# A change to a kernel

A Trainium2 kernel in Tile. Each change is traced through the code before it is run; then its result is given, and at the end why.

## The inputs

From the reference program:

~~~python
D_MODEL = 1024
BATCH = 1
SEQ = 1024
DEPTH = 1
RWKV_HEADS = 8
RWKV_HEAD_DIM = 64
RWKV_WIDTH = RWKV_HEADS * RWKV_HEAD_DIM
DECAY_LORA = 64
AAA_LORA = 64
GATE_LORA = 160
RWKV_SIZES = (RWKV_WIDTH, RWKV_WIDTH, RWKV_WIDTH, DECAY_LORA, AAA_LORA, GATE_LORA)
RWKV_COLS = sum(RWKV_SIZES)
RWKV_GN_EPS = 64e-5
LRU_WIDTH = 512
LRU_BLOCKS = 8
LRU_BLOCK_DIM = LRU_WIDTH // LRU_BLOCKS
CONV_WIDTH = 4
LRU_C = 8.0
ATTN_HEAD_DIM = 64
DILATION_PAIRS = ((128, 1), (512, 4), (2048, 16))
N_GROUPS = len(DILATION_PAIRS)
HEADS_PER_GROUP = 4
ATTN_HEADS = N_GROUPS * HEADS_PER_GROUP
ATTN_WIDTH = ATTN_HEADS * ATTN_HEAD_DIM
ATTN_OUT_WIDTH = HEADS_PER_GROUP * ATTN_HEAD_DIM
BLK = 128
N_BUCKETS = 32
MAX_DISTANCE = 2048
NEG_INF = -1e30
N_BRANCHES = 3
D_FF = 4 * D_MODEL
RMS_EPS = 1e-6
IN_SIZES = (RWKV_COLS, LRU_WIDTH, LRU_WIDTH, ATTN_WIDTH, ATTN_WIDTH, ATTN_WIDTH, N_BRANCHES * D_MODEL)
D_IN = sum(IN_SIZES)
kernel_name = 'hybrid_rwkv7_rglru_dilated_attn_block'
~~~

The reference program's inputs, by name, type and shape:

~~~text
x: float32 [1, 1024, 1024]
rel_bias: float32 [32, 12]
norm_mix_g: float32 [1, 1024]
w_in: float32 [1, 1024, 8224]
rwkv_mu: float32 [1, 1824]
rwkv_w0: float32 [1, 512]
rwkv_w_up: float32 [1, 64, 512]
rwkv_a0: float32 [1, 512]
rwkv_a_up: float32 [1, 64, 512]
rwkv_g_up: float32 [1, 160, 512]
rwkv_k_k: float32 [1, 512]
rwkv_k_a: float32 [1, 512]
rwkv_r_k: float32 [1, 8, 64]
rwkv_ln_g: float32 [1, 512]
rwkv_ln_b: float32 [1, 512]
proj_a: float32 [1, 512, 1024]
conv_w: float32 [1, 4, 512]
conv_b: float32 [1, 512]
lru_wa: float32 [1, 8, 64, 64]
lru_ba: float32 [1, 512]
lru_wx: float32 [1, 8, 64, 64]
lru_bx: float32 [1, 512]
lru_lambda: float32 [1, 512]
proj_b: float32 [1, 512, 1024]
q_norm_g: float32 [1, 64]
k_norm_g: float32 [1, 64]
proj_c: float32 [1, 256, 1024]
w_out: float32 [1, 1024, 1024]
norm_mlp_g: float32 [1, 1024]
mlp_up: float32 [1, 1024, 4096]
mlp_down: float32 [1, 4096, 1024]
~~~

## The kernel

This version passes the check below. Parts that the changes do not touch are left out, as marked.

~~~python
import math
from contextlib import ExitStack, nullcontext
import numpy as np
import concourse.bass as bass
import concourse.tile as tile
from concourse import mybir
from concourse._compat import with_exitstack
F32 = mybir.dt.float32
F32R = mybir.dt.float32r
AF = mybir.ActivationFunctionType
ALU = mybir.AluOpType
AX = mybir.AxisListType
PSUM = bass.MemoryType.PSUM
DRAM = bass.MemoryType.DRAM
P = 128
T = 1024
D = 1024
KT = D // P
H = 512
DFF = 4096
RW = 512
LW = 512
KAPPA = math.exp(-0.5)
GN_EPS = 64e-5
RMS_EPS = 1e-6
NEG = -1e30
C_R, C_K, C_V, C_W, C_G = 0, 512, 1024, 1536, 1664
C_BX, C_BY, C_Q, C_KK, C_VV, C_Z = 1824, 2336, 2848, 3616, 4384, 5152
DILS = (1, 4, 8)
C_R_COLS = 320
N_BUCKETS = 32
MAX_DISTANCE = 2048
EW = 384
def _bucket(d):
    me = N_BUCKETS // 2
    d = np.maximum(d, 0)
    large = me + (
        np.log(np.maximum(d, 1).astype(np.float32) / np.float32(me))
        / np.float32(math.log(MAX_DISTANCE / me))
        * np.float32(N_BUCKETS - me)
    ).astype(np.int32)
    large = np.minimum(large, N_BUCKETS - 1)
    return np.where(d < me, d, large)
def shape_consts():
# ... lines 45 to 60 left out
    for gi, dil in enumerate(DILS):
        valid = (rel >= 0) & (rel <= 128) if gi < 2 else (rel >= 0) & (rel < 128) & (rel % 2 == 0)
        oh = np.zeros((33, EW), np.float32)
        bk = _bucket(np.maximum(rel, 0) * dil)
# ... lines 65 to 67 left out
    return g, r, a
PAR_ROWS = {}
def _par_layout():
    n = na = 0
    for name, cnt in (
        ("ng", 8), ("cw", 16), ("cb", 4), ("ba", 4), ("bx", 4), ("lam", 4), (None, 0),
        ("mur", 4), ("muk", 4), ("muv", 4), ("muw", 1), ("mug", 2), ("w0", 4), ("a0", 4), ("kk", 4), ("ka", 4),
        ("rk", 4), ("lng", 4), ("lnb", 4), ("qg", 1), ("kg", 1), ("mg", 8),
    ):
        if name is None:
            na = n
            continue
        PAR_ROWS[name] = n
        n += cnt
    return na, n
N_PAR_A, N_PAR = _par_layout()
def inv_sqrt(nc, dst, src, scale, eps, v, y, t):
    V = nc.vector
    V.tensor_scalar(v, src, scale, eps, ALU.mult, ALU.add)
    nc.scalar.activation(y, v, AF.Sqrt)
    V.reciprocal(y, y)
    V.tensor_tensor(t, y, y, ALU.mult)
    V.tensor_tensor(t, t, v, ALU.mult)
    V.tensor_scalar(t, t, -0.5, 1.5, ALU.mult, ALU.add)
    V.tensor_tensor(dst, y, t, ALU.mult)
def spread(S, dst, src):
    for h in range(2):
        s = src(h)
        n = dst.shape[1]
        S.dma_start(dst[64 * h : 64 * h + 64, :], bass.AP(tensor=s.tensor, offset=s.offset, ap=[[0, 64], [1, n]]))
@with_exitstack
def hybrid_block(ctx, tc, io, out, dbg=None):
    nc = tc.nc
    V, A, G, S, PE = nc.vector, nc.scalar, nc.gpsimd, nc.sync, nc.tensor
    dbg = dbg or {}
    cp = ctx.enter_context(tc.tile_pool(name="cp", bufs=1))
    wp = ctx.enter_context(tc.tile_pool(name="wp", bufs=1))
    dr = ctx.enter_context(tc.tile_pool(name="dr", bufs=1, space=DRAM))
    pg = ctx.enter_context(tc.tile_pool(name="pg", bufs=2, space=PSUM))
    pw = ctx.enter_context(tc.tile_pool(name="pw", bufs=1, space=PSUM))
    def psum(tag, bufs, name):
        return pw.tile([P, 512], F32, tag=tag, name=name, bufs=bufs)
    ya_d = dr.tile([RW, T], F32, name="ya_d")
    yb_d = dr.tile([LW, T], F32, name="yb_d")
    yc_d = dr.tile([P, T], F32, name="yc_d")
    eb_d = dr.tile([3, 12, EW], F32, name="eb_d")
    bias_d = dr.tile([3, 4, P, EW], F32, name="bias_d")
    ss_d = dr.tile([3, 8, T], F32, name="ss_d")
    rk_d = dr.tile([3, 64, P], F32, name="rk_d")
    cw_d = dr.tile([2, 3, 16, P], F32, name="cw_d")
    v_d = dr.tile([3, 8, P, 256], F32, name="v_d")
    qk_d = dr.tile([3, 2, 2, P, T], F32, name="qk_d")
    io = dict(io)
    io["st_d"] = dr.tile([3, 2, 32, P], F32, name="st_d")
    io["mg_d"] = [dr.tile([KT, P, T], F32, name=f"mg{b}_d") for b in range(2)]
    hpool = tc.tile_pool(name="hT", bufs=1)
    hp = hpool.__enter__()
    hh_t = hp.tile([P, KT, T], F32R, name="hh")
    hl_t = hp.tile([P, KT, T], F32R, name="hl")
    n1 = tc.tile_pool(name="n1", bufs=2)
    np1 = n1.__enter__()
    x2d = io["x"][0]
    xts = []
    def load_x(i):
        xts.append(np1.tile([P, D], F32, tag="xt", name=f"xt{i}", bufs=KT))
        S.dma_start(xts[i], x2d[i * P : (i + 1) * P, :])
    load_x(0)
    cg = cp.tile([P, 258], F32, name="cg")
    S.dma_start(cg, io["c_g"])
    for i in range(1, 4):
        load_x(i)
    ident, ones_blk, headsel = cg[:, 0:128], cg[:, 128:256], cg[:, 256:258]
    par = cp.tile([P, N_PAR], F32, name="par")
    der = cp.tile([P, 64], F32, name="der")
    sst = cp.tile([P, 3, 2, 2, 2, 8], F32, name="sst")
    V.memset(der[:, 63:64], 1.0)
    A.activation(der[:, 63:64], der[:, 63:64], AF.Sqrt)
    rows = lambda ap: ap.rearrange("o (r c) -> (o r) c", c=P)
    def load_pars(name, n0, n1, srcs, engine):
        stg = np1.tile([n1 - n0, P], F32, name=f"stg_{name}")
        V.memset(stg, 0.0)
        for key, off, ap in srcs:
            r0 = PAR_ROWS[key] - n0
            engine.dma_start(stg[r0 : r0 + ap.shape[0], off : off + ap.shape[1]], ap)
        def finish():
            pps = pg.tile([P, 512], F32, tag="g", name=f"pps_{name}")
            PE.transpose(pps[:, : n1 - n0], stg, ident[: n1 - n0, : n1 - n0])
            V.tensor_copy(par[:, n0:n1], pps[:, : n1 - n0])
        return finish
    mu = io["rwkv_mu"]
    load_pars("n", 0, 8, [("ng", 0, rows(io["norm_mix_g"]))], A)()
    lru_pars = load_pars("a", 8, N_PAR_A, [(k, 0, rows(io[n])) for k, n in (
        ("cb", "conv_b"), ("ba", "lru_ba"), ("bx", "lru_bx"), ("lam", "lru_lambda"))]
        + [("cw", 0, io["conv_w"].rearrange("o j (r c) -> (o j r) c", c=P))], G)
    def pc(key, i=0, n=P):
        return par[0:n, PAR_ROWS[key] + i : PAR_ROWS[key] + i + 1]
    def prange(key, n):
        return par[:, PAR_ROWS[key] : PAR_ROWS[key] + n]
    def omu(i, n=P):
        return der[0:n, i : i + 1]
    def tiny_rsqrt(pool, dst, src, scale, eps, shape, nm, bufs=2):
        tmp = [pool.tile(shape, F32, tag=f"rs_{t}", name=f"rs{t}_{nm}", bufs=bufs) for t in "vyt"]
        inv_sqrt(nc, dst, src, scale, eps, *tmp)
    def load_w(src, shape, nm):
        raw = wp.tile(shape, F32, tag="wraw", name=f"wr_{nm}", bufs=2)
        S.dma_start(raw, src)
        hi = wp.tile(shape, F32R, tag="whi", name=f"wh_{nm}", bufs=3)
        lo = wp.tile(shape, F32R, tag="wlo", name=f"wl_{nm}", bufs=3)
        A.copy(hi, raw)
        G.tensor_tensor(lo, raw, hi, ALU.subtract)
        return hi, lo
    def mm3(ps, pairs, first=True, last=True):
        n = len(pairs)
        for i, (lh, ll, rh, rl) in enumerate(pairs):
            PE.matmul(ps, lh, rh, start=first and i == 0, stop=False)
            PE.matmul(ps, lh, rl, start=False, stop=False)
            PE.matmul(ps, ll, rh, start=False, stop=last and i == n - 1)
    def load_cols(w2d, c0, n, nm):
        return load_w(w2d[:, c0 : c0 + n].rearrange("(k p) c -> p k c", p=P), [P, KT, n], nm)
    def gemm_pieces(w2d, c0, n, hh, hl, nm, evac, w=None):
        hi, lo = w or load_cols(w2d, c0, n, nm)
        for hf in range(2):
            ps = pg.tile([P, 512], F32, tag="g", name=f"g_{nm}_{hf}")
            mm3(ps[:n, :], [(hi[:, k, :], lo[:, k, :], hh[hf][:, k, :], hl[hf][:, k, :]) for k in range(KT)])
            evac(ps, hf)
            yield
    def norm_tile(pool, xt, nm, bufs=2):
        xn = pool.tile([P, D], F32, tag="nxn", name=f"xn_{nm}", bufs=bufs)
        ss = pool.tile([P, 1], F32, tag="nss", name=f"ss_{nm}", bufs=2)
        rs = pool.tile([P, 1], F32, tag="nrs", name=f"rs_{nm}", bufs=2)
        A.activation(xn, xt, AF.Square, accum_out=ss)
        tiny_rsqrt(pool, rs, ss, 1.0 / D, RMS_EPS, [P, 1], nm)
        V.tensor_scalar(xn, xt, rs, None, ALU.mult)
        return xn
    def norm_split(xns, gkey, hh, hl, ks, nm):
        for k in ks:
            ps = psum("w", 2, f"nt_{nm}{k}")
            for i in range(4):
                PE.transpose(ps[:, i * P : (i + 1) * P], xns[i][:, k * P : (k + 1) * P], ident)
            gcol = pc(gkey, k)
            last = A.activation(hh[:, k, :], ps, AF.Copy, scale=gcol)
            V.scalar_tensor_tensor(hl[:, k, :], ps, gcol, hh[:, k, :], ALU.mult, ALU.subtract)
        return last
    w_in = io["w_in"][0]
    hh, hl = ([t[:, :, hf * H : hf * H + H] for hf in range(2)] for t in (hh_t, hl_t))
    pieces = lambda c0, n, nm, evac, w=None: gemm_pieces(w_in, c0, n, hh, hl, nm, evac, w)
    gemm = lambda *args: [None for _ in pieces(*args)]
    def norm_half(hf):
        xns = [norm_tile(np1, xts[i], f"m{i}", 4) for i in range(4 * hf, 4 * hf + 4)]
        return norm_split(xns, "ng", hh[hf], hl[hf], range(KT), f"m{hf}")
    w0 = {(0, x): load_cols(w_in, c, P, f"w0{x}") for x, c in enumerate((C_BX, C_BY))}
    for i in range(4, KT):
        load_x(i)
    norm_half(0)
    def late_pars():
        load_pars("b", N_PAR_A, N_PAR, [("mur", 0, rows(mu[:, 0:1664])), ("mug", 0, mu[:, 1664:1824].rearrange("o (r c) -> (o r) c", c=80))]
            + [(k, 0, rows(io[n])) for k, n in (
                ("w0", "rwkv_w0"), ("a0", "rwkv_a0"), ("kk", "rwkv_k_k"), ("ka", "rwkv_k_a"), ("lng", "rwkv_ln_g"), ("lnb", "rwkv_ln_b"), ("mg", "norm_mlp_g"))]
            + [("rk", 0, io["rwkv_r_k"].rearrange("o (r h) c -> (o r) (h c)", h=2))]
            + [(k, o, io[n]) for k, n in (("qg", "q_norm_g"), ("kg", "k_norm_g")) for o in (0, 64)], S)()
        V.tensor_scalar(der[:, 0:15], prange("mur", 15), -1.0, 1.0, ALU.mult, ALU.add)
        V.tensor_scalar(der[:, 15:19], prange("kk", 4), -1.0, None, ALU.mult)
        V.tensor_scalar(der[:, 19:23], prange("ka", 4), -1.0, 1.0, ALU.mult, ALU.add)
        V.scalar_tensor_tensor(der[:, 23:24], pc("qg"), 0.125, pc("kg"), ALU.mult, ALU.mult)
        for j, key in enumerate(("w0", "a0", "ka", "kk")):
            V.tensor_scalar(der[:, 24 + 4 * j : 28 + 4 * j], prange(key, 4), 0.5, None, ALU.mult)
    if "no_lru" not in dbg:
        lru(tc, io, dbg, pieces, psum, pc, der, yb_d, lambda: norm_half(1), w0, lru_pars)
        bias_tiles(tc, io, psum, eb_d, bias_d)
    else:
        norm_half(1)
        lru_pars()
        bias_tiles(tc, io, psum, eb_d, bias_d)
    late_pars()
    if "hT" in dbg:
        S.dma_start(dbg["hT"][0], hh_t.bitcast(F32))
        S.dma_start(dbg["hT"][1], hl_t.bitcast(F32))
    n1.__exit__(None, None, None)
    with tc.tile_pool(name="vp", bufs=1) as vp:
        values = attn_values(tc, io, hh_t, hl_t, load_w, mm3, pg, vp, v_d)
        qks = attn_qk(tc, pieces, vp, pg, qk_d, cg, sst, ss_d, rk_d)
        if "no_rwkv" not in dbg:
            rwkv(tc, io, dbg, gemm, pieces, psum, pc, omu, der, cg, ya_d, tiny_rsqrt, values, qks)
        for f in (values, qks):
            for _ in f:
                pass
    ths, yc, pws = {}, [], []
    def load_pc(m):
        raw = wp.tile([P, 2, 256], F32, tag="wraw", name=f"p2r{m}", bufs=2)
        S.dma_start(raw, io["proj_c"][0][:, m * P : (m + 2) * P].rearrange("(k p) c -> p k c", p=P))
        wh = gt.tile([P, 2, 256], F32R, tag="pwh", name=f"p2h{m}", bufs=1)
        wl = gt.tile([P, 2, 256], F32R, tag="pwl", name=f"p2l{m}", bufs=1)
        A.copy(wh, raw)
        G.tensor_tensor(wl, raw, wh, ALU.subtract)
        return wh, wl
    gt_p = tc.tile_pool(name="gt", bufs=1)
    gt = gt_p.__enter__()
    gy = gt
    gy_p = tc.tile_pool(name="gy", bufs=1)
    gy2 = gy_p.__enter__()
    zs = gate_c_z(tc, pieces, gt, ths)
    def fills():
        yield from gate_ab(tc, io, pieces, pg, gt, gy2, wp, ya_d, yb_d, load_w, mm3)
        for cc in range(2):
            yc.append([gt.tile([P, T], F32R, tag=t, name=f"{t}2{cc}", bufs=2) for t in ("yh", "yl")])
        raw = wp.tile([P, T], F32, tag="wraw", name="yr2", bufs=2)
        S.dma_start(raw, yc_d)
        A.copy(yc[0][0], raw)
        V.tensor_tensor(yc[0][1], raw, yc[0][0], ALU.subtract)
        pws.append(load_pc(0))
        for _ in range(4):
            next(zs)
            yield
    fill = fills() if "mixers_only" not in dbg else iter(())
    if "no_attn" not in dbg:
        attention(tc, io, dbg, psum, der, cg, yc_d, yc, bias_d, sst, rk_d, cw_d, v_d, qk_d, fill)
    for _ in fill:
        pass
    gy_p.__exit__(None, None, None)
    if "mixers_only" in dbg:
        gt_p.__exit__(None, None, None)
        hpool.__exit__(None, None, None)
        return
    mp = tc.tile_pool(name="mh", bufs=1, side="right")
    mhp = mp.__enter__()
    mhi, mlo = ([[mhp.tile([P, H], F32R, name=f"{nm}{k}{hf}") for hf in range(2)] for k in range(KT)] for nm in ("mhi", "mlo"))
    last = gates_c(tc, io, psum, gt, zs, ths, mhi, mlo, yc, load_pc, pws[0], mm3)
    gt_p.__exit__(None, None, None)
    hpool.__exit__(None, None, None)
    tail(tc, io, last, dbg, psum, pg, mp, mhi, mlo, load_w, mm3, gemm_pieces, norm_tile, norm_split, out)
def attn_values(tc, io, hh, hl, load_w, mm3, pg, wp, v_d):
    nc = tc.nc
    A, S = nc.scalar, nc.sync
    w_in = io["w_in"][0]
    for g, dil in enumerate(DILS):
        wv = [load_w(w_in[512 * q : 512 * q + 512, C_VV + 256 * g : C_VV + 256 * g + 256].rearrange("(k p) c -> p k c", p=P),
                     [P, 4, 256], f"wv{g}{q}") for q in range(2)]
        sub = lambda t, k: t[:, k, :].rearrange("p (i r) -> p r i", r=dil)
        for s in range(8):
            if dil == 1:
                sel = lambda t, k: t[:, k, s * P : (s + 1) * P]
            elif dil == 4:
                sel = lambda t, k: sub(t, k)[:, s // 2, (s % 2) * P : (s % 2 + 1) * P]
            else:
                sel = lambda t, k: sub(t, k)[:, s, :]
            ps = pg.tile([P, 512], F32, tag="g", name=f"v{g}{s}")
            mm3(ps[:, 0:256], [(sel(hh, k), sel(hl, k), wv[k // 4][0][:, k % 4, :], wv[k // 4][1][:, k % 4, :]) for k in range(KT)])
            vo = wp.tile([P, H], F32, tag="vo", name=f"vo{g}{s}", bufs=4)
            A.copy(vo[:, 0:256], ps[:, 0:256])
            S.dma_start(v_d[g, s], vo[:, 0:256])
            yield
def attn_qk(tc, pieces, wp, pg, qk_d, cg, sst, ss_d, rk_d):
    nc = tc.nc
    V = nc.vector
    ident = cg[:, 0:128]
    hsel = wp.tile([P, 2], F32R, name="hsel")
    nc.gpsimd.tensor_copy(hsel, cg[:, 256:258])
    for g in range(3):
        for cc in range(2):
            for x, c0 in ((0, C_Q), (1, C_KK)):
                def ev(ps, hf, g=g, cc=cc, x=x):
                    dil = DILS[g]
                    n = H // dil
                    zo = wp.tile([P, dil, n], F32, tag="vo", name=f"zo{g}{cc}{x}{hf}", bufs=4)
                    nc.scalar.copy(zo.rearrange("p r i -> p i r"), ps.rearrange("p (i r) -> p i r", r=dil))
                    nc.sync.dma_start(qk_d[g, x, cc].rearrange("p (r i) -> p r i", r=dil)[:, :, hf * n : hf * n + n], zo)
                    sqh = wp.tile([P, H], F32R, tag="vo", name=f"zqh{g}{cc}{x}{hf}", bufs=4)
                    sql = wp.tile([P, H], F32R, tag="vo", name=f"zql{g}{cc}{x}{hf}", bufs=4)
                    sq = wp.tile([P, H], F32, tag="vo", name=f"zsq{g}{cc}{x}{hf}", bufs=4)
                    zf = zo.rearrange("p r i -> p (r i)")
                    nc.scalar.activation(sqh, zf, AF.Square)
                    nc.vector.tensor_tensor(sq, zf, zf, ALU.mult)
                    nc.gpsimd.tensor_tensor(sql, sq, sqh, ALU.subtract)
                    ps = pg.tile([P, 512], F32, tag="g", name=f"zss{g}{cc}{x}{hf}")
                    nc.tensor.matmul(ps[0:2, :], hsel, sqh, start=True, stop=False)
                    nc.tensor.matmul(ps[0:2, :], hsel, sql, start=False, stop=True)
                    nc.vector.tensor_copy(sq[0:2, :], ps[0:2, :])
                    o = ss_d[g, 4 * cc + 2 * x : 4 * cc + 2 * x + 2, :].rearrange("h (r i) -> h r i", r=dil)
                    nc.sync.dma_start(o[:, :, hf * n : hf * n + n], sq[0:2, :].rearrange("h (r i) -> h r i", r=dil))
                yield from pieces(c0 + 256 * g + P * cc, P, f"z{x}{g}{cc}", ev)
        tmp = wp.tile([64, 4, P], F32, tag="vo", name=f"rq{g}", bufs=4)
        r = tmp[:, 0, :]
        nc.sync.dma_start(r, ss_d[g].rearrange("c (s t) -> (c s) t", t=P))
        inv_sqrt(nc, r, r, 1.0 / 64, RMS_EPS, *(tmp[:, i, :] for i in range(1, 4)))
        nc.sync.dma_start(rk_d[g], r)
        ps = pg.tile([P, 512], F32, tag="g", name=f"rkt{g}")
        nc.tensor.transpose(ps[:, 0:64], r, ident[0:64, 0:64])
        V.tensor_copy(sst[:, g, :, :, :, :].rearrange("p c x h s -> p (c x h s)"), ps[:, 0:64])
def rwkv(tc, io, dbg, gemm, pieces, psum, pc, omu, der, cg, ya_d, tiny_rsqrt, values, qks):
    nc = tc.nc
    V, A, G, S, PE = nc.vector, nc.scalar, nc.gpsimd, nc.sync, nc.tensor
    ident, ones_blk, headsel = cg[:, 0:128], cg[:, 128:256], cg[:, 256:258]
    half = [slice(0, 64), slice(64, 128)]
    with tc.tile_pool(name="rc", bufs=1) as rc, tc.tile_pool(name="rf", bufs=2) as rf, tc.tile_pool(
        name="ru", bufs=2
    ) as ru, tc.tile_pool(name="rt", bufs=2) as rt, tc.tile_pool(name="rd", bufs=2, space=DRAM) as rd:
        cr = rc.tile([P, C_R_COLS], F32, name="cr")
# ... lines 365 to 370 left out
        rst = rc.tile([P, 256], F32, name="rst")
        V.memset(rst, 1.0)
        V.memset(rst[:, 0::64], 0.0)
        wau = rc.tile([P, RW], F32, name="wau")
        S.dma_start(wau[0:64, :], io["rwkv_w_up"][0])
        S.dma_start(wau[64:128, :], io["rwkv_a_up"][0])
        gu = rc.tile([80, 2, RW], F32, name="gu")
        S.dma_start(gu, io["rwkv_g_up"][0].rearrange("(j p) c -> p j c", p=80))
        uvts = [rc.tile([P, 2, 2, 2, 64], F32, name=f"uvt{b}") for b in range(2)]
        x32ts = [rc.tile([P, 2, P], F32, name=f"x32t{b}") for b in range(2)]
        ltos = [rc.tile([P, 2, P], F32, name=f"lto{b}") for b in range(2)]
        for t in (*uvts, *x32ts, *ltos):
            G.memset(t, 0.0)
        zl = rc.tile([P, 16], F32, name="zl")
        def shift_evac(dst, mui, mucol, n, zi):
            def ev(ps, hf):
                f = dst(hf)
                A.activation(f, ps[:n, :], AF.Copy, scale=omu(mui, n))
                V.scalar_tensor_tensor(f[:, 1:H], ps[:n, 0 : H - 1], mucol, f[:, 1:H], ALU.mult, ALU.add)
                if hf == 0:
                    V.tensor_copy(zl[:n, zi : zi + 1], ps[:n, H - 1 : H])
                else:
                    V.scalar_tensor_tensor(f[:, 0:1], zl[:n, zi : zi + 1], mucol, f[:, 0:1], ALU.mult, ALU.add)
            return ev
        wa = rc.tile([P, T], F32, name="wa")
        xg = rc.tile([80, 2, T], F32, name="xg")
        def lora():
            gemm(C_W, P, "xwa", shift_evac(lambda hf: wa[:, hf * H : hf * H + H], 12, pc("muw"), P, 12))
            for j in range(2):
                gemm(C_G + 80 * j, 80, f"xg{j}",
                     shift_evac(lambda hf, j=j: xg[:, j, hf * H : hf * H + H], 13 + j, pc("mug", j, 80), 80, 13 + j))
            for hf in range(2):
                sl = slice(hf * H, hf * H + H)
                A.activation(wa[0:64, sl], wa[0:64, sl], AF.Tanh)
                A.activation(xg[:, :, sl], xg[:, :, sl], AF.Sigmoid)
        fs, pins, dpins = {}, [], []
        def stream(nm, p):
            c0, mi = {"k": (C_K, 4), "r": (C_R, 0), "v": (C_V, 8)}[nm]
            def dst(hf):
                f = rf.tile([P, H], F32, tag=f"f{nm}", name=f"f{nm}{p}{hf}", bufs=4 if nm == "v" else 2)
                fs[(nm, p, hf)] = f
                return f
            return pieces(c0 + P * p, P, f"{nm}{p}", shift_evac(dst, mi + p, pc("mu" + nm, p), P, mi + p))
# ... lines 414 to 416 left out
        def phase_a(n):
# ... lines 418 to 422 left out
            t512 = lambda tag, bufs=1: ru.tile([P, H], F32, tag=tag, name=f"{tag}_{u}", bufs=bufs)
# ... lines 424 to 439 left out
            rn2 = ru.tile([P, 4, 2], F32, tag="rn2", name=f"rn2_{u}")
# ... lines 441 to 450 left out
            wc = ru.tile([P, 8], F32, tag="wc", name=f"wc_{u}")
            V.tensor_copy(wc, en.rearrange("p (c t) -> p c t", t=64)[:, :, 63])
            ar = ru.tile([P, 4, 4, 64], F32, tag="ar", name=f"ar_{u}")
            bk = ru.tile([P, 4, 4, 64], F32, tag="bk", name=f"bk_{u}")
# ... lines 455 to 458 left out
            lt = ru.tile([P, 2, 4, 64], F32, tag="lt", name=f"lt_{u}")
# ... lines 460 to 467 left out
            x16t = ru.tile([P, 8, 64], F32, tag="x16t", name=f"x16t_{u}")
            G.tensor_tensor(x16t, lt.rearrange("p h i t -> p (h i) t"), m_b.unsqueeze(1).to_broadcast([P, 8, 64]), ALU.mult)
            lc = ru.tile([P, 8, 16], F32, tag="lc", name=f"lc_{u}", bufs=1)
            V.tensor_reduce(lc, x16t.rearrange("p m (b t) -> p m t b", t=16), AX.X, ALU.add)
            ltd = rd.tile([8, 8, 16, 16], F32, tag="ltd", name=f"ltd_{u}")
            S.dma_start(ltd.rearrange("m b s t -> (b s) m t"), lc)
            gs = ru.tile([64, 16, 16], F32, tag="gs", name=f"gs_{u}", bufs=1)
            S.dma_start(gs.rearrange("p s t -> p (s t)"), ltd.rearrange("m b s t -> (m b) (s t)"))
            gx = ru.tile([64, 16, 16], F32, tag="gx", name=f"gx_{u}", bufs=1)
            gt = ru.tile([64, 64], F32, tag="gt", name=f"gt_{u}", bufs=1)
# ... lines 478 to 485 left out
            gxd = rd.tile([8, 8, 16, 16], F32, tag="gxd", name=f"gxd_{u}")
            S.dma_start(gxd.rearrange("m b s t -> (m b) (s t)"), gx.rearrange("p s t -> p (s t)"))
            xc = ru.tile([P, 8, 16], F32, tag="lc", name=f"xc_{u}", bufs=1)
# ... lines 489 to 492 left out
            units[n] = dict(rn2=rn2, wc=wc, ar=ar, bk=bk, lt=lt, x16t=x16t, xc=xc, x16=ru.tile([P, 8, 64], F32, tag="x16", name=f"x16_{u}"), fv=fv,
                            ysb=ru.tile([P, 4, 2, 64], F32, tag="ysb", name=f"ysb_{u}"),
                            st=ru.tile([P, 4, 2, 6], F32, tag="st", name=f"st_{u}", bufs=1),
                            mv=ru.tile([P, 4, 2, 2], F32, tag="mv", name=f"mv_{u}", bufs=1))
        def phase_a2(n):
            d = units[n]
            x16t, xc, x16 = d["x16t"], d["xc"], d["x16"]
            with tc.issue_after(dpins[-1].ins) if dpins else nullcontext():
                V.tensor_tensor(x16t.rearrange("p m (b t) -> p m b t", t=16), xc.unsqueeze(2).to_broadcast([P, 8, 4, 16]),
                                m_b.rearrange("p (b t) -> p b t", t=16).unsqueeze(1).to_broadcast([P, 8, 4, 16]), ALU.mult)
                V.transpose(x16.rearrange("p m t -> p (m t)"), x16t.rearrange("p m t -> p (m t)"))
        def phase_b(n, i, state):
# ... lines 505 to 512 left out
            PE.transpose(pt[:, 384:512], d["fv"][:, ti], ident)
            pins.append(mm)
            rz = rt.tile([P, 2, 2, 64], F32, tag="rz", name=f"rz_{w}")
            A.copy(rz[:, :, 1, :], v2(pt[:, 0:128]))
            bkt = rt.tile([P, 2, P], F32, tag="bkt", name=f"bkt_{w}")
# ... lines 518 to 521 left out
            ws = rt.tile([P, 2, 2, P], F32, tag="ws", name=f"ws_{w}")
            for h in range(2):
                hs = half[h]
                pw_ = psum("w", 2, f"wm_{w}{h}")
                for c in range(2):
                    PE.matmul(pw_[:, c * P : (c + 1) * P], bk[hs, i, 2 * c : 2 * c + 2, :].rearrange("p x t -> p (x t)"),
                              ar[hs, i, 1:3, :] if c == 0 else ar[hs, i, 0::3, :], start=True, stop=True)
                V.tensor_tensor(ws[:, h, :, :], v2(pw_[:, 0:256]), m_w.unsqueeze(1).to_broadcast([P, 2, P]), ALU.mult)
            lto = ltos[(4 * n + i) % 2]
# ... lines 531 to 537 left out
            qq = rt.tile([P, 2, 64], F32, tag="qq", name=f"qq_{w}", bufs=1)
# ... lines 539 to 555 left out
            z1 = rt.tile([P, 2, 2, 64], F32, tag="z1", name=f"z1_{w}", bufs=1)
# ... lines 557 to 564 left out
            for h in range(2):
                for c in range(2):
                    r = half[1 - c]
                    o = uvt[r, h, c, :, :].rearrange("p x d -> p (x d)")
                    if c == 0:
                        A.activation(o, pz[r, P * h : P * h + P], AF.Copy, scale=rn2[r, i, h : h + 1])
                    else:
                        V.tensor_scalar(o, pz[r, P * h : P * h + P], rn2[r, i, h : h + 1], None, ALU.mult)
            pb = [psum(f"ac{h}", 1, f"ac_{w}{h}") for h in range(2)]
# ... lines 574 to 578 left out
            rs = rt.tile([P, 2, P], F32, tag="rs", name=f"rs_{w}", bufs=1)
            dpins.append(V.tensor_tensor(v2(rs[:, 1, :]), v2(pb[1][:, 256:384]), i64.unsqueeze(1).to_broadcast([P, 2, 64]), ALU.add))
            V.tensor_tensor(rs[:, 0, :], pb[0][:, 256:384], ar[:, i, 2:4, :].rearrange("p c t -> p (c t)"), ALU.add)
            for c in range(2):
# ... lines 583 to 588 left out
                ns = rt.tile([P, 64], F32, tag="state", name=f"s_{w}{c}", bufs=3)
# ... lines 590 to 602 left out
        def phase_c(n):
            d = units.pop(n)
            p, hf = n // 2, n % 2
            u = f"{p}{hf}"
            sl = slice(hf * H, hf * H + H)
            cs = slice(p * P, (p + 1) * P)
            ysb, mv = d["ysb"], d["mv"]
            rk = ru.tile([P, H], F32, tag="sq", name=f"rk_{u}", bufs=1)
            for c in range(2):
                V.scalar_tensor_tensor(v44(rk)[:, :, c, :], d["ar"][:, :, 2 + c, :], pc("rk", p), d["bk"][:, :, 3 * c, :], ALU.mult, ALU.mult)
            ps = psum("w", 2, f"bo_{u}")
            PE.matmul(ps, ones_blk, rk, start=True, stop=True)
            ya = ru.tile([P, H], F32, tag="ec", name=f"ya_{u}", bufs=1)
            V.tensor_tensor(ya, ps, d["fv"], ALU.mult)
            rstd = ru.tile([P, 8], F32, tag="rstd", name=f"rstd_{u}", bufs=1)
            tiny_rsqrt(ru, rstd, mv.rearrange("p i h s -> p (i h) s")[:, :, 1], 1.0, GN_EPS, [P, 8], f"gn{u}")
            pt = psum("w", 2, f"yt_{u}")
            for i in range(4):
                for h in range(2):
                    V.tensor_scalar(ysb[:, i, h, :], ysb[:, i, h, :], mv[:, i, h, 0:1], rstd[:, 2 * i + h : 2 * i + h + 1],
                                    ALU.subtract, ALU.mult)
                PE.transpose(pt[:, i * P : (i + 1) * P], ysb[:, i, :, :].rearrange("p h d -> p (h d)"), ident)
            V.scalar_tensor_tensor(ya, pt, pc("lng", p), ya, ALU.mult, ALU.add)
            ps = psum("w", 2, f"g_{u}")
            for j in range(2):
                PE.matmul(ps, gu[:, j, cs], xg[:, j, sl], start=j == 0, stop=j == 1)
            V.scalar_tensor_tensor(ya, ya, pc("lnb", p), ps, ALU.add, ALU.mult)
            S.dma_start(ya_d[cs, sl], ya)
        def streams(p):
            for nm in "krv":
                yield from stream(nm, p)
        def take(it, n):
            for _ in range(n):
                next(it, None)
        lora()
        take(streams(0), 7)
        phase_a(0)
        phase_a2(0)
        st = None
        for n in range(8):
            p = n // 2
            if n % 2 == 0:
                st = None
                nxt = streams(p + 1) if p < 3 else iter(())
            for i in range(4):
                st = phase_b(n, i, st)
                if i == 0 and n < 7:
                    phase_a(n + 1)
                if i == 1 and n > 0:
                    phase_c(n - 1)
                if i == 1 and n < 7:
                    phase_a2(n + 1)
                if n % 2 == 0 and p < 3:
                    take(nxt, (2, 1, 2, 2)[i])
                else:
                    if n < 6:
                        take(values, 2)
                    take(qks, 1 if n < 6 or i % 2 == n % 2 else 2)
        phase_c(7)
        with tc.issue_after(pins[-1].ins):
            take(qks, 2)
        if "ya" in dbg:
            for p in range(4):
                S.dma_start(dbg["ya"][p * P : (p + 1) * P, :], ya_d[p * P : (p + 1) * P, :])
def lru(tc, io, dbg, pieces, psum, pc, der, yb_d, second_half, w0, lru_pars):
    nc = tc.nc
    V, A, G, S, PE = nc.vector, nc.scalar, nc.gpsimd, nc.sync, nc.tensor
    with tc.tile_pool(name="lc", bufs=1) as lc, tc.tile_pool(name="lu", bufs=2) as lu:
        zxs, gels, its = {}, {}, {}
        def start(c, x):
            if x == 0:
                zx = zxs[c] = lu.tile([P, T + 3], F32, tag="zx", name=f"zx{c}", bufs=2)
                V.memset(zx[:, 0:3], 0.0)
                its[(c, 0)] = pieces(C_BX + P * c, P, f"bx{c}", lambda ps, hf: A.copy(zx[:, 3 + hf * H : 3 + hf * H + H], ps), w0.get((c, 0)))
            else:
                gel = gels[c] = lu.tile([P, T], F32, tag="gel", name=f"gel{c}", bufs=2)
                its[(c, 1)] = pieces(C_BY + P * c, P, f"by{c}",
                                     lambda ps, hf: A.activation(gel[:, hf * H : hf * H + H], ps, AF.Gelu_apprx_tanh), w0.get((c, 1)))
        for key in ((0, 0), (0, 1), (1, 0)):
            start(*key)
            next(its[key])
        last = second_half()
        lru_pars()
        wg = {}
        for key in ("wa", "wx"):
            w = lc.tile([P, 4, P], F32, name=f"lru_{key}")
            G.memset(w, 0.0)
            src = io[f"lru_{key}"][0].rearrange("(c h) i j -> h i c j", h=2)
            for h in range(2):
                S.dma_start(w[64 * h : 64 * h + 64, :, 64 * h : 64 * h + 64], src[h])
            wg[key] = w
        tl = lambda nm: lc.tile([P, 4], F32, name=f"lt_{nm}")
        lam = tl("lam")
        for i in range(4):
            V.tensor_copy(lam[:, i : i + 1], pc("lam", i))
        e, s, s2, q, sp = tl("e"), tl("s"), tl("s2"), tl("q"), tl("sp")
        V.scalar_tensor_tensor(e, lam, -1.0, lam, ALU.mult, ALU.max)
        with tc.issue_after(last.ins):
            A.activation(e, e, AF.Exp, scale=-1.0)
        V.tensor_scalar(s, e, 2.0, None, ALU.add)
        V.reciprocal(s, s)
        V.tensor_tensor(s, s, e, ALU.mult)
        V.tensor_tensor(s2, s, s, ALU.mult)
        V.memset(q, 1.0 / 19.0)
        for k in range(17, 0, -2):
            V.tensor_tensor(q, q, s2, ALU.mult)
            V.tensor_scalar(q, q, 1.0 / k, None, ALU.add)
        V.tensor_tensor(q, q, s, ALU.mult)
        V.tensor_scalar(sp, lam, -1.0, 0.0, ALU.mult, ALU.max)
        V.scalar_tensor_tensor(sp, q, 2.0, sp, ALU.mult, ALU.add)
        spp, spn = tl("spp"), tl("spn")
        V.tensor_scalar(spp, sp, 8.0, None, ALU.mult)
        V.tensor_scalar(spn, sp, -8.0, None, ALU.mult)
        for c in range(4):
# ... lines 717 to 722 left out
            xc = lu.tile([P, T], F32, tag="xc", name=f"xc{c}", bufs=1)
# ... lines 724 to 727 left out
            for key, bk in (("wa", "ba"), ("wx", "bx")):
                gt[key] = lu.tile([P, T], F32, tag="g" + key, name=f"g{key}{c}", bufs=1)
# ... lines 730 to 734 left out
            th = lu.tile([P, T], F32, tag="th", name=f"th{c}", bufs=1)
            A.activation(th, gt["wa"], AF.Tanh, scale=spp[:, c : c + 1])
            aa = lu.tile([P, T], F32, tag="laa", name=f"laa{c}", bufs=1)
# ... lines 738 to 747 left out
            yb = lu.tile([P, T], F32, tag="yb", name=f"yb{c}", bufs=1)
# ... lines 749 to 752 left out
def attention(tc, io, dbg, psum, der, cg, yc_d, yc, bias_d, sst, rk_d, cw_d, v_d, qk_d, fill):
    nc = tc.nc
    V, A, G, S, PE = nc.vector, nc.scalar, nc.gpsimd, nc.sync, nc.tensor
    ident, headsel = cg[:, 0:128], cg[:, 256:258]
    gcol = der[:, 23:24]
    with tc.tile_pool(name="ac", bufs=1) as ac, tc.tile_pool(name="au", bufs=2) as au:
        zt, rqks, vts, biases, stats, ogs, pins = {}, {}, {}, {}, {}, {}, []
        def load(cc, g):
            for x in range(2):
                z = zt[(cc, g, x)] = au.tile([P, T], F32, tag=f"z{x}", name=f"z{x}_{g}{cc}", bufs=2)
                S.dma_start(z, qk_d[g, x, cc])
        def prep(cc, g):
            u = f"{g}{cc}"
            bias = biases[(cc, g)] = au.tile([P, 2, 256], F32, tag="bias", name=f"bias{u}", bufs=2)
# ... lines 767 to 770 left out
            for hf in range(2):
                rb = au.tile([P, H], F32, tag="bc", name=f"rb{u}{hf}")
# ... lines 773 to 775 left out
            stats[(cc, g)] = au.tile([P, 2, 2, 8], F32, tag="stat", name=f"stat{u}", bufs=4)
        def tiles(cc, g, sp, po):
# ... lines 778 to 780 left out
            bias, stat = biases[(cc, g)], stats[(cc, g)]
            los = [0 if (dil == 1 and s > 0) or (dil == 4 and s % 2 == 1) else 128 for s in (2 * sp, 2 * sp + 1)]
            for h in range(2):
                hs = slice(64 * h, 64 * h + 64)
                pl = psum("s", 2, f"l{u}{sp}{h}")
                lg = au.tile([P, 2, 256], F32, tag="lg", name=f"lg{u}{sp}{h}")
                nm = au.tile([P, 2], F32, tag="nm", name=f"nm{u}{sp}{h}")
                for q in range(2):
                    s, lo = 2 * sp + q, los[q]
                    mm = PE.matmul(pl[:, 256 * q + lo : 256 * q + 256], q_[hs, s * P : (s + 1) * P],
                              kn[hs, s * P + lo - 128 : (s + 1) * P], start=True, stop=True)
                    V.scalar_tensor_tensor(lg[:, q, lo:256], pl[:, 256 * q + lo : 256 * q + 256], rqk[:, 8 * h + s : 8 * h + s + 1],
                                           bias[:, h, lo:256], ALU.mult, ALU.add)
                pins.append(mm)
                if los[0] == los[1]:
                    V.tensor_reduce(stat[:, 0, h, 2 * sp : 2 * sp + 2], lg[:, :, los[0] : 256], AX.X, ALU.max)
                else:
                    for q in range(2):
                        V.tensor_reduce(stat[:, 0, h, 2 * sp + q : 2 * sp + q + 1], lg[:, q, los[q] : 256], AX.X, ALU.max)
# ... lines 800 to 804 left out
                ptS = au.tile([P, 2, 2, P], F32, tag="ptS", name=f"ptS{u}{sp}{h}")
# ... lines 806 to 809 left out
                if los[0] == los[1]:
                    b0 = los[0] // 128
                    A.copy(ptS[:, :, b0:2, :], p4[:, :, b0:2, :])
                else:
                    for q in range(2):
                        b0 = los[q] // 128
# ... lines 816 to 823 left out
        def combine_rows(cc, g):
# ... lines 825 to 827 left out
            st32 = au.tile([32, P], F32, tag="st32", name=f"st32{g}{cc}", bufs=1)
            V.tensor_copy(st32, ps[0:32, 0:P])
            S.dma_start(io["st_d"][g, cc], st32)
            for x in range(2):
                t = rows[(cc, g, x)] = ac.tile([16, P], F32, tag=f"row{g}{x}", name=f"row{g}{x}{cc}")
# ... lines 833 to 836 left out
        def combine(cc):
            E = V if cc else G
# ... lines 839 to 841 left out
            small = lambda nm: ac.tile([16, P], F32, tag=nm, name=f"{nm}{cc}")
# ... lines 843 to 846 left out
            for g in range(3):
                c = row[(0, 0)] if g == 0 else small(f"cw{g}")
                E.tensor_tensor(as_nat(c, g), nat(row[(g, 0)], g), as_nat(mx, g), ALU.subtract)
                A.activation(c, c, AF.Exp)
                cw.append(c)
            den = mx
            for g in range(3):
                E.tensor_tensor(as_nat(t, g) if g else den, as_nat(cw[g], g) if g else cw[0], nat(row[(g, 1)], g) if g else row[(0, 1)], ALU.mult)
                if g > 0:
                    E.tensor_tensor(den, den, t, ALU.add)
# ... lines 857 to 860 left out
            for hf in range(2):
                sl = slice(hf * H, hf * H + H)
                y = ac.tile([P, H], F32, tag="y", name=f"yc{cc}{hf}")
                for g, dil in enumerate(DILS):
                    cb = au.tile([P, H], F32, tag="bc", name=f"cb{cc}{hf}{g}")
# ... lines 866 to 868 left out
                    else:
                        t = au.tile([P, H], F32, tag="lg", name=f"yt{cc}{hf}{g}")
# ... lines 871 to 873 left out
                if cc == 0:
                    S.dma_start(yc_d[:, sl], y)
                elif yc:
                    A.copy(yc[1][0][:, sl], y)
                    V.tensor_tensor(yc[1][1][:, sl], y, yc[1][0][:, sl], ALU.subtract)
# ... lines 879 to 882 left out
        def filler(n, lag=6):
            nonlocal owed
            owed += n
            while owed >= 1:
                owed -= 1
                with tc.issue_after(pins[-lag].ins) if len(pins) >= lag else nullcontext():
                    next(fill, None)
        load(*units[0])
# ... lines 891 to 893 left out
        for n, (cc, g) in enumerate(units):
            ogs[(cc, g)] = ac.tile([P, T], F32, tag=f"og{g}", name=f"og{g}{cc}", bufs=2 if g == 0 else 1)
            vt = vts[(cc, g)] = au.tile([P, 8, P], F32, tag="vt", name=f"vt{g}{cc}", bufs=1)
            S.dma_start(vt, v_d[g, :, :, cc * P : (cc + 1) * P].rearrange("s p c -> p s c"))
            for sp in range(4):
# ... lines 899 to 901 left out
                V.tensor_copy(ogs[(cc, g)][:, sp * 256 : (sp + 1) * 256], po[:, 0:256])
                if sp == 0 and n > 0 and n + 1 < 6:
                    load(*units[n + 1])
                if sp == 1 and n + 1 < 6:
                    prep(*units[n + 1])
                if sp == 2 and n == 3:
                    combine(0)
            combine_rows(cc, g)
        filler(7, 1)
        combine(1)
def bias_tiles(tc, io, psum, eb_d, bias_d):
    nc = tc.nc
    V, S, PE = nc.vector, nc.sync, nc.tensor
    with tc.tile_pool(name="eb", bufs=1) as ab:
        ce = ab.tile([33, 3 * EW], F32, name="ce")
        S.dma_start(ce, io["c_e"])
        rb = ab.tile([33, 12], F32, name="rb")
        nc.gpsimd.memset(rb, 1.0)
        S.dma_start(rb[0:32, :], io["rel_bias"])
        eb = ab.tile([12, 3, EW], F32, name="eb")
# ... lines 922 to 929 left out
def gate_ab(tc, io, pieces, pg, gt, gy2, wp, ya_d, yb_d, load_w, mm3):
    nc = tc.nc
    V, A, G, S = nc.vector, nc.scalar, nc.gpsimd, nc.sync
    steps = [(b, m) for b in (1, 0) for m in range(KT)]
    ys, wts, ths = {}, {}, {}
    def z_steps(b, m):
        def ev(ps, hf):
            th = ths[(b, m, hf)] = gt.tile([P, H], F32, tag="th", name=f"th{b}{m}{hf}", bufs=4)
            A.activation(th, ps, AF.Tanh, scale=0.5)
        yield from pieces(C_Z + b * D + m * P, P, f"zg{b}{m}", ev)
    def load_y(b):
        for k in range(4):
            raw = wp.tile([P, T], F32, tag="wraw", name=f"yr{b}{k}", bufs=2)
            S.dma_start(raw, (yb_d if b else ya_d)[k * P : (k + 1) * P, :])
            pool = gt if k < 2 else gy2
            h = pool.tile([P, T], F32R, tag="yh", name=f"yh{b}{k}", bufs=2)
            l = pool.tile([P, T], F32R, tag="yl", name=f"yl{b}{k}", bufs=2)
            A.copy(h, raw)
            (G if k % 2 else V).tensor_tensor(l, raw, h, ALU.subtract)
            ys[(b, k)] = (h, l)
    def proj_steps(b, m):
        if m % 2 == 0:
            w = io["proj_b" if b else "proj_a"][0][:, m * P : (m + 2) * P]
            wts[b] = load_w(w.rearrange("(k p) c -> p k c", p=P), [P, 4, 256], f"p{b}{m}")
        if m == 0:
# ... lines 955 to 957 left out
        for hf in range(2):
            sl = slice(hf * H, hf * H + H)
            th = ths.pop((b, m, hf))
            if b == 0:
                tb = gt.tile([P, H], F32, tag="tb", name=f"tb{m}{hf}", bufs=2)
                S.dma_start(tb, io["mg_d"][0][m, :, sl])
            ps = pg.tile([P, 512], F32, tag="g", name=f"pj{b}{m}{hf}")
# ... lines 965 to 975 left out
def gate_c_z(tc, pieces, gt, ths):
    for m in range(KT):
        def ev(ps, hf):
            th = ths[(m, hf)] = gt.tile([P, H], F32, tag="th", name=f"th2{m}{hf}", bufs=4)
            tc.nc.scalar.activation(th, ps, AF.Tanh, scale=0.5)
        yield from pieces(C_Z + 2 * D + m * P, P, f"zg2{m}", ev)
def gates_c(tc, io, psum, gt, zs, ths, mhi, mlo, yc, load_pc, pw, mm3):
    nc = tc.nc
    V, A, G, S = nc.vector, nc.scalar, nc.gpsimd, nc.sync
    for m in range(KT):
        if m % 2 == 0:
            wh, wl = pw if m == 0 else load_pc(m)
        ms = slice((m % 2) * P, (m % 2 + 1) * P)
        for hf in range(2):
            sl = slice(hf * H, hf * H + H)
            th = ths.pop((m, hf))
            tb = gt.tile([P, H], F32, tag="tb", name=f"tb2{m}{hf}", bufs=2)
            last = S.dma_start(tb, io["mg_d"][1][m, :, sl])
# ... lines 994 to 1001 left out
def tail(tc, io, last, dbg, psum, pg, mh_pool, mhi, mlo, load_w, mm3, gemm_pieces, norm_tile, norm_split, out):
    nc = tc.nc
    V, A, G, S = nc.vector, nc.scalar, nc.gpsimd, nc.sync
    x2d, outd = io["x"][0], out[0]
    with tc.tile_pool(name="x2", bufs=1) as xp:
        x2 = xp.tile([P, 8, D], F32, name="x2")
# ... lines 1008 to 1010 left out
        hh, hl = ([xp.tile([P, KT, H], F32R, name=f"{nm}0")] for nm in ("hh2", "hl2"))
        n2 = tc.tile_pool(name="n2", bufs=2)
        np2 = n2.__enter__()
        xns = {}
        for n in range(4):
# ... lines 1016 to 1018 left out
            for i in range(8):
                ps = psum("s", 2, f"wo{n}{i}") if i % 2 else pg.tile([P, 512], F32, tag="g", name=f"wo{n}{i}")
# ... lines 1021 to 1023 left out
                if n == 3:
                    xns[i] = norm_tile(np2, x2[:, i, :], f"f{i}", 8)
                    if i in (5, 6):
                        norm_split([xns[q] for q in range(4)], "mg", hh[0], hl[0], range(4 * i - 20, 4 * i - 16), "f0")
        mh_pool.__exit__(None, None, None)
        if "x2" in dbg:
            for i in range(8):
                S.dma_start(dbg["x2"][i * P : (i + 1) * P, :], x2[:, i, :])
        with tc.tile_pool(name="h2", bufs=1, side="right") as h2:
            hh.append(h2.tile([P, KT, H], F32R, name="hh21"))
            hl.append(h2.tile([P, KT, H], F32R, name="hl21"))
            def second_half():
                norm_split([xns[q] for q in range(4, 8)], "mg", hh[1], hl[1], range(KT), "f1")
                n2.__exit__(None, None, None)
            second_half()
            with tc.tile_pool(name="wd", bufs=1) as wd, tc.tile_pool(name="mu", bufs=2) as mu:
                us = {}
                def up(f):
                    uh = mu.tile([P, T], F32R, tag="uh", name=f"uh{f}", bufs=4)
                    ul = mu.tile([P, T], F32R, tag="ul", name=f"ul{f}", bufs=4)
                    def ev(ps, hf):
                        sl = slice(hf * H, hf * H + H)
                        r = mu.tile([P, H], F32, tag="r", name=f"r{f}{hf}")
                        A.activation(r, ps, AF.Relu)
                        A.activation(uh[:, sl], r, AF.Square)
                        V.tensor_tensor(r, r, r, ALU.mult)
                        G.tensor_tensor(ul[:, sl], r, uh[:, sl], ALU.subtract)
                    [None for _ in gemm_pieces(io["mlp_up"][0], f * P, P, hh, hl, f"up{f}", ev)]
                    us[f] = (uh, ul)
                def down(c):
                    ws = []
                    for f in (2 * c, 2 * c + 1):
                        raw = wd.tile([P, D], F32, tag="draw", name=f"dr{f}", bufs=2)
                        S.dma_start(raw, io["mlp_down"][0][f * P : (f + 1) * P, :])
                        h = wd.tile([P, D], F32R, tag="dhi", name=f"dh{f}", bufs=4)
                        l = wd.tile([P, D], F32R, tag="dlo", name=f"dl{f}", bufs=4)
                        A.copy(h, raw)
                        G.tensor_tensor(l, raw, h, ALU.subtract)
                        ws.append((h, l))
                    for i in range(8):
                        ts_ = slice(i * P, (i + 1) * P)
# ... lines 1065 to 1078 left out
_INS = ['x', 'rel_bias', 'norm_mix_g', 'w_in', 'rwkv_mu', 'rwkv_w0', 'rwkv_w_up', 'rwkv_a0', 'rwkv_a_up', 'rwkv_g_up',
# ... lines 1080 to 1082 left out
def kernel(**inputs):
# ... lines 1084 to 1089 left out
    for name, a in given.items():
        arrays[f"in_{name}_dram"] = a
        io[name] = nc.dram_tensor(f"in_{name}_dram", a.shape, mybir.dt.from_np(a.dtype), kind="ExternalInput").ap()
    out = nc.dram_tensor("out_0_dram", (1, T, D), F32, kind="ExternalOutput").ap()
# ... lines 1094 to 1098 left out
~~~

## The check

Each version is built for the chip and then run in the instruction-level simulator with its race detector on. The run must end, and the outputs must be finite and agree with the reference within bounds. A version can fail by a data race, a semaphore race, a deadlock, NaN or inf, wrong values, a read of memory that it has not written, or a refusal by the build. The simulator fills memory that was never written with NaN and refuses most reads of bytes that still belong to an earlier tile. Tile gives a tile its slot at its first write; tiles of one tag take their slots in the order in which the code first writes them, while other ready work may be reordered; a deadlock over slots is found when the kernel is built. The race detector takes semaphore waits and drains, with what follows from them, as order. Queue order serves between TensorE's matmuls and transposes, except in the row-tile case below; on another engine it does not order a compute instruction's write after an earlier compute instruction's read, whatever the distance. It also counts as data races, when nothing orders them, two engines on one PSUM bank and 32-partition quadrant, reads included; two matmuls from different row tiles of one tiling mode into one bank and quadrant; and two Pool instructions in which different Q7 cores both read or both write the same 16 partitions, the cores being counted from each operand's start partition. A wait on an engine's compute instruction covers its earlier compute instructions. Most reads of SBUF or PSUM bytes last written under another tensor's name are refused, padding included.

## Change 1, to the kernel above

~~~diff
--- before.py
+++ after.py
@@ -120,6 +120,9 @@
     io = dict(io)
     io["st_d"] = dr.tile([3, 2, 32, P], F32, name="st_d")
     io["mg_d"] = [dr.tile([KT, P, T], F32, name=f"mg{b}_d") for b in range(2)]
+    n_w, w3 = [0], []
+    w3p = tc.tile_pool(name="w3", bufs=1, side="right")
+    w3.append(w3p.__enter__())
     hpool = tc.tile_pool(name="hT", bufs=1)
     hp = hpool.__enter__()
     hh_t = hp.tile([P, KT, T], F32R, name="hh")
@@ -171,8 +174,10 @@
     def load_w(src, shape, nm):
         raw = wp.tile(shape, F32, tag="wraw", name=f"wr_{nm}", bufs=2)
         S.dma_start(raw, src)
-        hi = wp.tile(shape, F32R, tag="whi", name=f"wh_{nm}", bufs=3)
-        lo = wp.tile(shape, F32R, tag="wlo", name=f"wl_{nm}", bufs=3)
+        n_w[0] += 1
+        pool, bufs = (w3[-1], 1) if w3 and n_w[0] % 3 == 0 else (wp, 2)
+        hi = pool.tile(shape, F32R, tag="whi", name=f"wh_{nm}", bufs=bufs)
+        lo = pool.tile(shape, F32R, tag="wlo", name=f"wl_{nm}", bufs=bufs)
         A.copy(hi, raw)
         G.tensor_tensor(lo, raw, hi, ALU.subtract)
         return hi, lo
@@ -243,6 +248,8 @@
         S.dma_start(dbg["hT"][0], hh_t.bitcast(F32))
         S.dma_start(dbg["hT"][1], hl_t.bitcast(F32))
     n1.__exit__(None, None, None)
+    w3.pop()
+    w3p.__exit__(None, None, None)
     with tc.tile_pool(name="vp", bufs=1) as vp:
         values = attn_values(tc, io, hh_t, hl_t, load_w, mm3, pg, vp, v_d)
         qks = attn_qk(tc, pieces, vp, pg, qk_d, cg, sst, ss_d, rk_d)
@@ -260,6 +267,7 @@
         A.copy(wh, raw)
         G.tensor_tensor(wl, raw, wh, ALU.subtract)
         return wh, wl
+    w3.append(ctx.enter_context(tc.tile_pool(name="w4", bufs=1, side="right")))
     gt_p = tc.tile_pool(name="gt", bufs=1)
     gt = gt_p.__enter__()
     gy = gt
@@ -655,9 +663,12 @@
                 if n % 2 == 0 and p < 3:
                     take(nxt, (2, 1, 2, 2)[i])
                 else:
-                    if n < 6:
-                        take(values, 2)
-                    take(qks, 1 if n < 6 or i % 2 == n % 2 else 2)
+                    if n < 6 and i < 2:
+                        take(values, 4 + i)
+                    elif n < 6:
+                        take(qks, 2)
+                    else:
+                        take(qks, 1 if i % 2 == n % 2 else 2)
         phase_c(7)
         with tc.issue_after(pins[-1].ins):
             take(qks, 2)
~~~

### Trace

1. The diff, hunk by hunk.
 - Hunk 1: creates `n_w, w3 = [0], []` and enters a right-side SBUF pool `w3` before `hpool`.
 - Hunk 2: `load_w` counts its calls. Tags `whi`/`wlo` go from 3 slots in `wp` to 2 in `wp`, with every third call using a 1-slot pool at `w3[-1]` when the list is non-empty.
 - Hunk 3: after `n1` closes, `w3.pop()` and `w3p.__exit__`.
 - Hunk 4: a right-side pool `w4` is entered and appended before `gt`.
 - Hunk 5: in the odd-`n` turns of `rwkv`, `take(values, 2)` and `take(qks, 1)` per `i` become values 4 then 5 at i = 0, 1 and qks 2 at i = 2, 3. The n = 6, 7 turns keep their old counts.

2. Space. The largest `whi` or `wlo` tiles are [P, 8, 128] or [P, 4, 256] in 4-byte elements, so 1024 × 4 = 4096 bytes per partition. `wp` shrinks by one slot of each tag, 8 KiB. `w3` and later `w4` hold one slot of each, 8 KiB. The sum is unchanged while either pool is open and 8 KiB smaller between them. Growth is nil, so no total is needed.

3. Is the pool nesting legal? `w3` is opened on the right and closed before any other right-side pool opens; `n1` and `hT` are on the default side. `w4` is opened before `mh` and `h2`, both of which close before `ctx` unwinds, so the right side stays a stack. The same call with `side="right"` already serves `mh`. Nothing wrong there.

4. Does the `lru` phase still have three weight slots? Calls 1 and 2 are `w0` (0,0) and (0,1): 1 % 3 and 2 % 3 are nonzero, so both go to `wp`. Call 3 is `start(1, 0)` with `next(its[key])`: 3 % 3 == 0, giving `w3`. All three tiles are live across `second_half()`, each in its own slot. Call 4 takes the `wp` slot of call 1, call 5 that of call 2, call 6 the `w3` slot of call 3. That is the same ring of three as before. The loop lines that drive the rest of `lru` are left out, but slot reuse is identical, so their order meets the same releases as before.

5. What does `load_w` see in the `vp` block? `w3.pop()` empties the list, and the next append comes after that block. So `w3 and ...` is false for every call from `attn_values`, `attn_qk`, `lora` and `stream`, and each gets `(wp, 2)`. Where three sets of weights could live, two now can. The question becomes whether three are ever live at once.

6. `lora()` and `take(streams(0), 7)`: each `gemm_pieces` loads one pair and yields after each half. `streams(0)` has 3 × 2 = 6 yields, and the seventh `next` ends it. One set is live at a time.
 For n = 0, `take(nxt, (2, 1, 2, 2)[i])` gives k both halves; r half 0; r half 1 and v half 0; v half 1 and the end. Again one at a time, and neither `values` nor `qks` has begun. Two slots are enough.

7. Now n = 1, the first odd turn. At i = 0, `take(values, 4 + i)` is 4. The first `next` runs `wv = [load_w(...) for q in range(2)]` for g = 0, which fills both `wp` slots, then tile s = 0. Nexts 2 to 4 give s = 1, 2, 3. Before i = 1, do `phase_a(2)` or `phase_b` load weights through `load_w`? `phase_a(n + 1)` is called before the take at i = 0, and neither `load_w` nor `pieces` is passed to them in their printed lines; parts are left out. Nothing is rested on them.

8. At i = 1 the count is 4 + 1 = 5. Nexts 5 to 8 give s = 4 to 7; the eighth stops at the `yield` of s = 7. The ninth continues: the `for s` loop ends, g becomes 1, and the list builds `wv10` and `wv11`. These take the two slots freed by `wv00` and `wv01`, whose last readers, the s = 7 matmuls, are already issued. Then v10 (g = 1, s = 0) is computed and the generator pauses. The live sets are now `wv10` and `wv11`, each with matmuls for s = 1 to 7 still to come in code order.

9. At i = 2, `take(qks, 2)`. The first `next` of `attn_qk` reaches `pieces(c0 + 256 * g + P * cc, P, ...)`, which calls `load_cols` and then `load_w`. It asks for a third `whi` tile, `wh_z000`. Both slots belong to `wv10` and `wv11`. Tile would give it the slot of `wv10` once every accessor of `wv10` is done, and a release depends on all accessors. The accessors include the s = 1 to 7 matmuls of g = 1, since `wv[k // 4]` reads set 0 for k = 0 to 3 in each tile.

10. Could the scheduler simply run those later matmuls first? They write `ps = pg.tile(..., tag="g", name=f"v{g}{s}")`. The q piece writes `g_z000_0`, also tag `g` of `pg`, and this comes earlier in the code. Tiles of one tag are first written in code order, so v11 cannot be first written before `g_z000_0`. That tile's first write is a matmul with `hi` of `wh_z000`.
 The cycle is: `wh_z000` waits for the release of `wv10`; that release waits for the v11 to v17 matmuls; v11 waits for the first write of `g_z000_0`; that write waits for `wh_z000`. No reordering gets around it.

11. Check of the count against the old code. Before, values took 2 per `i`, so 8 per odd turn, exactly one group, but `qks` was interleaved while both `wv` sets were live: 2 + 1 = 3 sets in 3 slots. The new order drains a group before `qks` starts, which two slots would serve with 8 takes. The printed sum is 4 + 5 = 9, one too many, so the next group is opened early. `n < 6` holds at n = 1, so the branch is taken.

12. Does the ninth take ever turn harmless? Only at the end: 24 yields exist, so n = 5's surplus nexts find an ended generator and `next(it, None)` absorbs them. At n = 1 and n = 3 it opens g = 1 and g = 2. The stream pieces of n = 2 would ask for weight slots while `wv10` and `wv11` are still held as well, so the same tie recurs.

13. Remaining places, briefly. With `w4` open, `gate_ab` holds projection weights beside its z weights with partly unseen interleaving. Whether a ring of 2 plus 1 starting at the current `n_w` gives the same reuse turns on left-out lines and is not needed. `qks` total: 4 per odd turn as before, so later readers of `qk_d` see the same order.

14. Weighing. The cycle in step 10 is certain on every schedule and arises while slots are assigned at build, before any value is computed. No data race or stale read comes ahead of it. The forecast is a slot deadlock over `whi`/`wlo` in `wp`, crossed with the order of tag `g` in `pg`, found during the build.

Verdict before the run: it deadlocks (chance of passing: 4 in 100).

### Result

The version deadlocked.

~~~text
DeadlockException: Deadlock detected!
Tile wr_k2_3554 (needed by I-3555, InstDMACopy from kernel.py::176) is waiting for a slot of tag 'wraw' of pool 'wp' (bufs=2); all of that tag's slots are held by wr_z000_3072, wr_z100_3255.
Tile wh_z000_3074 (needed by I-3076, InstTensorCopy from kernel.py::181) is waiting for a slot of tag 'whi' of pool 'wp' (bufs=2); all of that tag's slots are held by wh_wv10_2933, wh_wv11_2939.
Tile gx_21_5239 (needed by I-5241, InstMemset from kernel.py::486) is waiting for a slot of tag 'gx' of pool 'ru' (bufs=1); all of that tag's slots are held by gx_20_4256.
If the tiles on a line above must be live at the same time, raise bufs= for their tag or give some of them another tag.
  line 1105, in kernel: with tile.TileContext(nc, schedule_with_timeline_sim=True) as tc:
~~~

## Trying a fix

Steps 8 to 11 found it: `take(values, 4 + i)` opens g = 1, so `wh_z000` waits on `wh_wv10` and `wh_wv11`. The `wraw` line follows, since `wr_z000` stays unconverted. The repair must stop each odd turn at eight values.

~~~diff
--- before.py
+++ after.py
@@ -665,5 +665,5 @@
                 else:
                     if n < 6 and i < 2:
-                        take(values, 4 + i)
+                        take(values, 4)
                     elif n < 6:
                         take(qks, 2)
~~~

Four takes at i = 0 and 1 end each odd turn on s = 7, so three turns give 24 tiles. Two qks takes finish one piece, so no weights stay live into the next stream. In n = 6 and 7 only qks loads. With `w4`, call k still reuses the slot of call k - 3, as in a ring of three. Space is unchanged by the patch. What remains is a hazard in left-out lines or in the new order, which seems unlikely. Chance of passing: 86 in 100.

The patched version passed the check.

The patched version passes, which confirms the cause; it was not run on a chip. It cures the fault and gives up only the ninth take; the pools stay. "must stop each odd turn" is too strong: a third `wp` slot would also break the cycle, its space untested, and n = 7 takes no values. "call k still reuses the slot of call k - 3" holds from the fourth call under `w4`, but the first call that `w4` serves gets a new slot; the ring was not tested alone.

## Why change 1 failed

Two rules decide: by the check, a tag's tiles are first written in code order; and, as step 9 has it, a slot frees only after every access to its tile. With two tags, `whi` and `g`, the two waits can close a cycle. Before the change `bufs=3` in `wp` protected these lines: it held both value pairs and one piece at once, so the interleaved takes of `values` and `qks` could pause anywhere within an odd turn.

On a chip. The build stops while the instructions are being ordered, so no program exists and nothing reaches a chip.

The trace in hindsight. The forecast was right, and by the real cause. Steps 8 to 10 decided it; step 11's claim that eight takes fit two slots is confirmed by the patched version.

Step 12 is false in "At n = 1 and n = 3 it opens g = 1 and g = 2", where "it" is the ninth take. After nine takes in n = 1, turn n = 3 runs takes 10 to 18. Group 2 opens at take 17, the eighth of that turn; the ninth gives v21. Step 13's "4 per odd turn" is true of n = 1, 3 and 5 only; n = 7 takes six from `qks`, before and after the change.

Step 7 set aside the left-out parts of `phase_a` and `phase_b`. Step 13 left open the `w4` ring in `gate_ab`; the patched version keeps it and passes.

To carry over. When a tag's slots are cut to what one generator holds, count its yields against each batch of takes. A batch that ends inside a group, by a take too few or too many, leaves that group on every slot; if another generator then asks for one before the group ends, and both also write tiles of a second tag, the waits can close a cycle.
